# A change to a kernel

A Trainium2 kernel in raw Bass. Each change is traced through the code before it is run; then its result is given, and at the end why.

## The inputs

From the reference program:

~~~python
D_MODEL = 2048
BATCH = 1
SEQ = 256
DEPTH = 1
N_MIXERS = 3
PLE_DIM = 256
NORM_EPS = 1e-6
NEG_INF = -1e30
TINY = 1e-30
Q_BLOCK = 128
N_BUCKETS = 32
BUCKET_MAX_DIST = 2048
N_BIAS_HEADS = 16
LRU_WIDTH = D_MODEL
LRU_BLOCKS = 8
LRU_BLOCK_W = LRU_WIDTH // LRU_BLOCKS
CONV_W = 4
LRU_C = 8.0
DIL_PATTERNS = ((128, 1), (512, 4), (2048, 16))
N_DIL = len(DIL_PATTERNS)
DIL_HEADS = 16
DIL_HEAD_DIM = 64
DIL_WIDTH = DIL_HEADS * DIL_HEAD_DIM
DIL_IN_COLS = N_DIL * 3 * DIL_WIDTH + DIL_WIDTH
NSA_HEADS = 16
NSA_KV_GROUPS = 4
NSA_REP = NSA_HEADS // NSA_KV_GROUPS
NSA_HEAD_DIM = 128
NSA_WIDTH = NSA_HEADS * NSA_HEAD_DIM
NSA_KV_WIDTH = NSA_KV_GROUPS * NSA_HEAD_DIM
CMP_BLOCK = 32
CMP_STRIDE = 16
CMP_HIDDEN = 512
SEL_BLOCK = 64
SEL_TOPK = 16
WIN = 512
SEL_QCHUNK = 16
FORCE_BONUS = 1e4
NSA_SPLITS = (NSA_WIDTH,) + (NSA_KV_WIDTH,) * 6 + (3 * NSA_HEADS, NSA_WIDTH)
NSA_IN_COLS = sum(NSA_SPLITS)
N_BRANCHES = 3
POOL_WINDOWS = (2, 4, 8, 16)
N_POOL_GROUPS = 4
def setup_inputs(seed=0):
    out = dict(first_inputs(seed))
    for name, value in second_inputs(seed + 1).items():
        if name != "x":
            out[name + "_2"] = value
    return out
def setup_inputs(seed=0):
    import zlib
    import numpy as np
    out = dict(_drawn_inputs(seed))
    spreads = {}
    factors = {'a_b_r': 32.078, 'a_b_i': 8.0, 'pool_scale_2': 3.157, 'rel_bias_2': 2.752}
    for name, (base, spread) in spreads.items():
        noise = np.random.default_rng([zlib.crc32(name.encode()), seed]).standard_normal(out[name].shape)
        drawn = base * np.exp(spread * noise) if base else spread * noise
        out[name] = jnp.asarray(drawn.astype(out[name].dtype))
    for name, factor in factors.items():
        out[name] = (out[name] * factor).astype(out[name].dtype)
    return out
~~~

## The kernel

This version passes the check below. Parts that the changes do not touch are left out, as marked.

~~~python
from contextlib import ExitStack
import numpy as np
import concourse.bass as bass
from concourse import mybir
F32 = mybir.dt.float32
F32R = mybir.dt.float32r
BF16 = mybir.dt.bfloat16
ALU = mybir.AluOpType
ACT = mybir.ActivationFunctionType
AX_X = mybir.AxisListType.X
P = 128
T = 256
D = 2048
KT = D // P
EPS = 1e-6
CONV_W = 4
LRU_C = 8.0
PLE = 256
POOL_WINDOWS = (2, 4, 8, 16)
# ... lines 20 to 22 left out
HEADS = 8
HD = 128
KV_HEADS = 2
GROUP = HEADS // KV_HEADS
IDX_HEADS = 16
IDX_DIM = 64
# ... lines 29 to 38 left out
WCOLS = 1024
CHUNK = 512
N_STAGE = 4
N_SPLIT = 4
AHEAD = N_SPLIT - 1
C_POOL, C_UCONV, C_CGATE, C_BGATE, C_Q, C_KV, C_QI, C_KI, C_WI = (
    0, 1024, 2048, 3072, 4096, 5120, 5632, 6656, 6720)
TAIL = IDX_DIM + IDX_HEADS
# ... lines 47 to 50 left out
VEC_COLS = 0
# ... lines 52 to 56 left out
CST_COLS = 3 * P + 4 * PAD_POOL + 1
def shape_constants():
    cst = np.zeros((P, CST_COLS), np.float32)
    cst[:, 0:P] = np.eye(P)
    cst[:, P:2 * P] = np.eye(P)[::-1]
    cst[0:IDX_DIM, 2 * P:3 * P] = np.tile(np.eye(IDX_DIM), 2)
# ... lines 63 to 75 left out
class Queue:
    def __init__(self, done):
        self.items = []
        self.done = done
        self.count = 0
    def put(self, make, after=(), signal=True):
        if signal:
            self.count += 1
        self.items.append((make, [t for t in after if t is not None], (self.done, 1) if signal else None))
        return (self.done, self.count) if signal else None
    def put_dma(self, make, sem, after=()):
        sem[1] += 16
        self.items.append((make, [t for t in after if t is not None], (sem[0], 16)))
        return (sem[0], sem[1])
    def play(self, engine):
        seen = {}
        for make, after, inc in self.items:
            for sem, value in after:
                if seen.get(sem.name, 0) < value:
                    engine.wait_ge(sem, value)
                    seen[sem.name] = value
            if make is None:
                continue
            ins = make(engine)
# ... lines 100 to 107 stand in the diff
def build(nc, x_in, p_in, vec_in, cst_in, ahead_in, onehot_in, table_in, rev_dram,
          ple_proj, ple_gate, a_in, a_r, a_i, a_out, w_in, w_tail, pool_w, w_branch, w_gate, w_out, w_up, w_down,
          out):
    with ExitStack() as ctx:
        def sem(name):
            return ctx.enter_context(nc.semaphore(name))
        cursor = [(nc.sbuf_base + 63) // 64 * 64]
# ... lines 115 to 124 left out
        stage = fixed("stage", [P, N_STAGE, WCOLS])
        w_hi = fixed("w_hi", [P, N_SPLIT, WCOLS], F32R)
        w_lo = fixed("w_lo", [P, N_SPLIT, WCOLS], F32R)
        vec = fixed("vec", [P, VEC_COLS])
        cst = fixed("cst", [P, CST_COLS])
        ones = fixed("ones", [P, P])
        ident_b = fixed("ident_b", [P, P], BF16)
        tmp = [fixed(f"tmp{i}", [P, 2 * T]) for i in range(4)]
# ... lines 133 to 141 left out
        dummy = fixed("dummy", [P, 1])
# ... lines 143 to 146 left out
        def pair(name, kts, offset, offset_lo=None):
            lo_at = offset + kts * T * 4 if offset_lo is None else offset_lo
            return at(name + "_hi", [P, kts, T], F32R, offset), at(name + "_lo", [P, kts, T], F32R, lo_at)
        u1_hi, u1_lo = pair("u1", KT, region_a)
# ... lines 151 to 160 left out
        xb = at("xb", [P, 4, T + CONV_W - 1], F32, o)
# ... lines 162 to 164 left out
        xc = at("xc", [P, 4, T], F32, o + 2048)
# ... lines 166 to 171 left out
        bias = at("bias", [P, HEADS, T], F32, region_c)
# ... lines 173 to 189 left out
        gates = at("gates", [P, 4, T], F32, o + 14336)
# ... lines 191 to 193 left out
        conv_y = at("conv_y", [P, 4, T], F32, y_base + 4096)
        conv_u = at("conv_u", [P, 4, T], F32, y_base + 8192)
        d_hi = at("d_hi", [P, 4, T], F32R, y_base + 12288)
        acc = [[ctx.enter_context(nc.psum_tensor(f"acc{s}{b}", [P, 2, T], F32)) for b in range(2)] for s in range(2)]
        misc = [ctx.enter_context(nc.psum_tensor(f"misc{i}", [P, 2 * T], F32)) for i in range(4)]
        sp_q = Queue(None)
        scalar = Queue(sem("scalar_done"))
# ... lines 201 to 207 stand in the diff
        bias_in = [sem("bias_in"), 0]
        out_done = [sem("out_done"), 0]
        def act(out, in_, func, after=(), bias=None, scale=None, accum=None):
            kw = {}
            if bias is not None:
                kw["bias"] = bias
            if scale is not None:
                kw["scale"] = scale
            if accum is not None:
                kw["accum_out"] = accum
            return scalar.put(lambda e: e.activation(out, in_, func, **kw), after)
        def tt(out, a, b, op, after=()):
            return vector.put(lambda e: e.tensor_tensor(out, a, b, op), after)
        def ts(out, a, s1, s2, op0, op1, after=()):
            if s2 is None:
                return vector.put(lambda e: e.tensor_scalar(out, a, s1, None, op0), after)
            return vector.put(lambda e: e.tensor_scalar(out, a, s1, s2, op0, op1), after)
        def stt(out, a, s, b, op0, op1, after=()):
            return vector.put(lambda e: e.scalar_tensor_tensor(out=out, in0=a, scalar=s, in1=b, op0=op0, op1=op1), after)
        def vec_do(make, after=()):
            return vector.put(make, after)
        def mm(out, lhs, rhs, start, stop, after=(), signal=False):
            return tensor.put(lambda e: e.matmul(out, lhs, rhs, start=start, stop=stop, skip_group_check=True),
                              after, signal)
        def v_of(name, i):
            return vec[:, VEC[name][0] + i:VEC[name][0] + i + 1]
        def c_of(name):
            return cst[:, CST[name][0]:CST[name][0] + CST[name][1]]
        def as32(ap):
            return ap.bitcast(F32)
        def split(hi, lo, src, after=()):
            t_hi = act(hi, src, ACT.Copy, after)
            return tt(lo, src, as32(hi), ALU.subtract, [t_hi])
        tiles = []
# ... lines 242 to 247 stand in the diff
                fn()
            else:
                job(now[0] + delay, fn)
        def job(step, fn):
            jobs.setdefault(step, []).append(fn)
# ... lines 253 to 279 stand in the diff
        def chunk_tiles(s, w, c0, act_hi, act_lo, ready, kts, k0=0):
            got_tiles = []
            per = WCOLS // CHUNK
            for i in range(0, kts, per):
# ... lines 284 to 303 stand in the diff
            chunk_no[0] += 1
            tiles.extend(chunk_tiles(s, w, c0, act_hi, act_lo, ready, kts, k0))
            job(len(tiles) - 1, lambda: epilogue(s))
        def chunk_pair(first, second, between=None):
            sets = (chunk_no[0] % 2, (chunk_no[0] + 1) % 2)
            chunk_no[0] += 2
            a, b = (chunk_tiles(s, *q_[:5], q_[6]) for s, q_ in zip(sets, (first, second)))
            for n, tile in enumerate(t_ for pair_ in zip(a, b) for t_ in pair_):
                if between and n == between[0]:
                    between[1]()
                tiles.append(tile)
            job(len(tiles) - 2, lambda: first[5](sets[0]))
            job(len(tiles) - 1, lambda: second[5](sets[1]))
        def block_tile(w, n0, banks, act_hi, act_lo, needs, epilogue):
            src = w[n0:n0 + 2].rearrange("b (k p) d -> p (b k) d", p=P)
            def products(hi, lo):
                got = []
                for b in range(2):
                    for e in range(2):
                        for kk in range(2):
                            kt = 2 * b + kk
                            c = kt * 256 + e * P
                            o_ = banks[b][:, e, :]
                            wh, wl = hi[:, c:c + P], lo[:, c:c + P]
                            got += [(o_, wh, act_hi[:, kt, :], kk == 0 and e == 0, False),
# ... lines 329 to 335 stand in the diff
        norm = {}
        misc_free = [None] * 4
        tmp_free = [[] for _ in range(4)]
        def flat(ap):
            return ap.rearrange("p k t -> p (k t)")
        def both(rstd):
            return rstd[:, :].unsqueeze(1).broadcast_to([P, 2, T])
        def square_sums(bank, parts, after, first=True, last=True):
            todo = [(part, t_) for part in parts for t_ in range(TOK_TILES)]
            for i, (part, t_) in enumerate(todo):
                t = mm(misc[bank][:, T + t_:T + t_ + 1], part[:, t_ * P:(t_ + 1) * P], ones[:, 0:1],
                       first and i == 0, last and i >= len(todo) - TOK_TILES, list(after) + [misc_free[bank]],
                       signal=i == len(todo) - 1)
            return t
        def rms(bank, after):
            t = act(rstd_col[:, :], misc[bank][:, T:T + TOK_TILES], ACT.Sqrt, after, bias=c_of("eps"), scale=1.0 / D)
            t = vec_do(lambda e: e.reciprocal(rstd_col[:, :], rstd_col[:, :]), [t])
            t = tt(rstd_diag[:, :, :], c_of("ident").unsqueeze(1).broadcast_to([P, TOK_TILES, P]),
                   rstd_col[:, :].unsqueeze(2).broadcast_to([P, TOK_TILES, P]), ALU.mult, [t])
            return mm(misc[bank][:, 0:T], ones[:, :], flat(rstd_diag[:, :, :]), True, True, [t], signal=True)
        def rms_u(after, readers):
            t = act(rstd_u[:, :], misc[0][:, 0:T], ACT.Copy, [rms(0, after)] + readers)
# ... lines 358 to 364 stand in the diff
                t = stt(lo[:, kt + d, :], x[:, kt + d, :], v_of(gain, kt + d), as32(hi[:, kt + d, :]), ALU.mult,
                        ALU.subtract, [got[d]])
# ... lines 367 to 381 stand in the diff
                t = tt(z_, z2_, e_, ALU.mult, [t])
                tt(z2_, z_, z_, ALU.mult, [t])
                state["series"] = vec_do(lambda e: e.memset(s_, 1.0 / 17), [])
            def term(odd):
                t = tt(s_, s_, z2_, ALU.mult, [state["series"]])
                state["series"] = ts(s_, s_, 1.0 / odd, None, ALU.add, None, [t])
            def result():
                t = tt(s_, s_, z_, ALU.mult, [state["series"]])
                t = ts(e_, lam, -1.0, 0.0, ALU.mult, ALU.max, [t])
                t = stt(z_, s_, 2.0, e_, ALU.mult, ALU.add, [t])
                t = ts(decay, z_, LRU_C, None, ALU.mult, None, [t])
                state["decay"] = ts(neg_decay, z_, -LRU_C, None, ALU.mult, None, [t])
            job(step, argument)
            odds = range(15, 0, -2)
            for n, odd in enumerate(odds):
                job(step + 1 + n, lambda odd=odd: term(odd))
            job(step + 1 + len(odds), result)
        decay, neg_decay = sp[:, 2, :], sp[:, 3, :]
        u1_ready = {}
        state = {}
        sq = {"t": None}
# ... lines 403 to 409 stand in the diff
            if j == 0:
                sq["t"] = vec_do(lambda e: e.tensor_copy(squares[:, :], b[:, :]), [t])
            else:
                sq["t"] = tt(squares[:, :], squares[:, :], b[:, :], ALU.add, [t, sq["t"]])
# ... lines 414 to 420 stand in the diff
            job(j + 3, lambda j=j: first_squares(j))
        job(12, first_rms)
        softplus(16)
        xc_ready, h_ready, xb_free = {}, {}, {}
        def xb_epilogue(c):
            def go(s):
                got = [tt(xb[:, 2 * b:2 * b + 2, CONV_W - 1:], acc[s][b][:, :, :], both(rstd_u), ALU.mult,
                          [tile_done[-1], state["rstd0"], t_xb_pad] + xb_free.get(c - 1, [])) for b in range(2)]
                evacuated(s, got)
                state["xb", c] = got
                if c == 0:
# ... lines 432 to 457 stand in the diff
                           [tile_done[-1]] + h_ready.get(c - 1, []), bias=v_of(name, 4 * c + j)) for j in range(4)]
                misc_free[n] = misc_free[n + 1] = got[3]
                state[key] = got[3]
                if key == "i":
                    state["xc_read"] = tile_done[-1]
                    plan_scan(c)
            banks = [misc[n + b][:, :].rearrange("p (k t) -> p k t", k=2) for b in range(2)]
            block_tile(w, 2 * c, banks, xc_hi, xc_lo, lambda: [xc_ready[c], misc_free[n], misc_free[n + 1]], go)
        def plan_scan(c):
            def decays():
                for j in range(4):
                    act(a_buf[:, j, :], r_buf[:, j, :], ACT.Exp, [state["r"], state["decay"]],
                        scale=neg_decay[:, 4 * c + j:4 * c + j + 1])
            def tanhs():
                for j in range(4):
                    state["a"] = act(t_buf[:, j, :], r_buf[:, j, :], ACT.Tanh, [state["xc_read"]],
                                     scale=decay[:, 4 * c + j:4 * c + j + 1])
# ... lines 475 to 497 left out
        def gate_epilogue(c):
            def go(s):
                ys = [y[:, 4 * c + 2 * b:4 * c + 2 * b + 2, :] for b in range(2)]
                got = [tt(ys[b], acc[s][b][:, :, :], both(rstd_u), ALU.mult, [tile_done[-1], state["rstd0"]])
                       for b in range(2)]
# ... lines 503 to 528 left out
        def add_squares(src, after, first):
            t = act(tmp[2][:, :], src, ACT.Square, list(after) + tmp_free[2])
            if first:
                sq["t"] = vec_do(lambda e: e.tensor_copy(squares[:, :], tmp[2][:, :]), [t, sq["t"]])
            else:
                sq["t"] = tt(squares[:, :], squares[:, :], tmp[2][:, :], ALU.add, [t, sq["t"]])
            tmp_free[2] = [sq["t"]]
            return t
        def all_squares():
            return [squares[:, 0:T], squares[:, T:2 * T]]
        def y_gained(s, b, c, gain, after):
            for d in range(2):
                kt = 4 * c + 2 * b + d
                t = act(y[:, kt, :], acc[s][b][:, d, :], ACT.Copy, after, scale=v_of(gain, kt))
            return t
        def y_epilogue(c, gain):
            def go(s):
                got = []
                for b in range(2):
                    y_gained(s, b, c, gain, [tile_done[-1], y_ready.get(KT // 2 - 1)])
                    got.append(add_squares(flat(acc[s][b][:, :, :]), [], c == 0 and b == 0))
                evacuated(s, got)
# ... lines 551 to 561 stand in the diff
                t_rstd = rms(1, [t_sum])
                got = [y_gained(s, b, 3, gain, []) for b in range(2)]
                state["y"] = got[1]
                evacuated(s, got)
                then(t_rstd)
            return go
        def residual_pair(j, t_rstd, after=()):
            b = tmp[j % 2]
            row = misc[1][:, 0:T].unsqueeze(1).broadcast_to([P, 2, T])
            t = tt(b[:, :].rearrange("p (k t) -> p k t", k=2), y[:, 2 * j:2 * j + 2, :], row, ALU.mult,
                   [t_rstd] + list(after) + tmp_free[j % 2])
            misc_free[1] = t
            t = tt(flat(x[:, 2 * j:2 * j + 2, :]), flat(x[:, 2 * j:2 * j + 2, :]), b[:, :], ALU.add, [t])
            tmp_free[j % 2] = [t]
# ... lines 576 to 578 left out
        def load_p():
            state["p32"] = scalar.put_dma(lambda e: e.dma_start(p32[:, :], p_in), p_in_sem, [tile_done[-1], y_ready[7]])
# ... lines 581 to 589 left out
        p_in_sem = [sem("p_in"), 0]
# ... lines 591 to 651 left out
        def bias_rev():
            t = mm(misc[1][0:HEADS, 0:REV], table[:, :], onehot[:, :], True, True, [state["late"], misc_free[1]],
                   signal=True)
# ... lines 655 to 660 left out
        def tail_chunk(epilogue):
            s = chunk_no[0] % 2
            chunk_no[0] += 1
            per = KT // 2
            for k0 in range(0, KT, per):
                src = w_tail[:, k0:k0 + per, :]
                def products(hi, lo, k0=k0):
                    got = []
                    for dk in range(per):
                        kt = k0 + dk
                        c = slice(dk * TAIL, (dk + 1) * TAIL)
                        o_ = acc[s][0][0:TAIL, 0, :]
                        xh, xl = u2_hi[:, kt, :], u2_lo[:, kt, :]
                        got += [(o_, hi[:, c], xh, kt == 0, False), (o_, hi[:, c], xl, False, False),
                                (o_, lo[:, c], xh, False, kt == KT - 1)]
# ... lines 676 to 682 stand in the diff
            t = tt(kiwi[0:TAIL, :], acc[s][0][0:TAIL, 0, :], rstd_u[0:TAIL, :], ALU.mult,
                   [tile_done[-1], state["rstd2"]] + tmp_free[3])
            evacuated(s, [t])
            def spread():
                t1 = mm(misc[1][:, 0:T], cst[0:IDX_DIM, CST["twice"][0]:CST["twice"][0] + P], kiwi[0:IDX_DIM, :],
                        True, True, [t, misc_free[1]], signal=True)
                for t_ in range(TOK_TILES):
                    t2 = mm(misc[2][:, t_ * IDX_HEADS:(t_ + 1) * IDX_HEADS], kiwi[0:TAIL, t_ * P:(t_ + 1) * P],
                            cst[0:TAIL, IDX_DIM:TAIL], True, True, [t, misc_free[2]], signal=True)
                tmp_free[3] = [t2]
                state["ki"] = misc_free[1] = act(ki[:, :], misc[1][:, 0:T], ACT.Copy, [t1])
                state["wi"] = misc_free[2] = act(wi[:, :, :].rearrange("p t h -> p (t h)"),
                                                 misc[2][:, 0:TOK_TILES * IDX_HEADS], ACT.Copy, [t2],
                                                 scale=IDX_HEADS ** -0.5)
            soon(1, spread)
        def copy_epilogue(dst, j0, key, scale=1.0):
# ... lines 699 to 704 left out
        def kv_chunk():
            s = chunk_no[0] % 2
            chunk_no[0] += 1
            for i in range(0, KT, 2):
                src = w_in[i * P:(i + 2) * P, C_KV:C_KV + CHUNK].rearrange("(k p) n -> p k n", p=P)
                def products(hi, lo, i=i):
                    got = []
                    for dk in range(2):
                        kt = i + dk
                        xh, xl = u2_hi[:, kt, :], u2_lo[:, kt, :]
                        for j in range(KV_HEADS):
                            c = dk * CHUNK + j * HD
                            o_ = acc[s][0][:, j, :]
                            wh, wl = hi[:, c:c + HD], lo[:, c:c + HD]
                            got += [(o_, wh, xh, kt == 0 and j == 0, False), (o_, wh, xl, False, False),
                                    (o_, wl, xh, False, kt == KT - 1)]
                        for t_ in range(TOK_TILES):
                            c = dk * CHUNK + KV_HEADS * HD
                            o_ = acc[s][1][:, t_, :]
                            tok = slice(t_ * P, (t_ + 1) * P)
                            wh, wl = hi[:, c:c + KV_HEADS * HD], lo[:, c:c + KV_HEADS * HD]
# ... lines 726 to 732 stand in the diff
                for t_ in range(TOK_TILES):
                    t2 = act(v[:, t_, :], acc[s][1][:, t_, :], ACT.Copy, [tile_done[-1], state["rstd2"]],
                             scale=rstd_col[:, t_:t_ + 1])
                evacuated(s, [t1, t2])
                state["k"], state["v"] = t1, t2
            job(len(tiles) - 1, epilogue)
# ... lines 739 to 742 left out
        def score_dots(n, t_, heads, nk):
            for i, h in enumerate(heads):
                bank = score_banks(n)[h % 2]
                lo_p = (h % 2) * IDX_DIM
                tok = mm(misc[bank][:, i // 2 * nk:(i // 2 + 1) * nk],
                         qi[lo_p:lo_p + IDX_DIM, h // 2, t_ * P:(t_ + 1) * P],
                         ki[lo_p:lo_p + IDX_DIM, 0:nk], True, True, [state["qi"], state["ki"], misc_free[bank]],
                         signal=i == len(heads) - 1)
# ... lines 751 to 766 left out
        def topk_round(t_, r, nk):
            src = score[:, t_, 0:nk] if r == 0 else left[:, 0:nk]
# ... lines 769 to 774 left out
        def a_logits(n, t_, heads, nk):
            for i, h in enumerate(heads):
                o_ = misc[1][:, i * nk:(i + 1) * nk]
# ... lines 778 to 781 left out
                tok = mm(o_, ident_b[:, :], mask[:, t_, 0:nk], False, True, [state["mask"], state["identb"]],
                         signal=i == len(heads) - 1)
# ... lines 784 to 805 left out
        def a_turn(n, t_, heads, nk):
            for b in range(4):
                dst, src = misc[2][:, b * P:(b + 1) * P], prob[n % 2][:, b * P:(b + 1) * P]
                tok = tensor.put(lambda e, dst=dst, src=src: e.transpose(dst, src, c_of("ident")),
                                 [unit[n], misc_free[2]], b == 3)
# ... lines 811 to 817 left out
        def a_values(n, t_, heads, nk):
            kb = nk // P
            for i, h in enumerate(heads):
                g = h // GROUP
                for b in range(kb):
                    tok = mm(misc[3][:, i * P:(i + 1) * P], v[:, b, g * HD:(g + 1) * HD],
                             prob_t[n % 2][:, i * kb + b, :], b == 0, b == kb - 1, [unit[n], state["v"], misc_free[3]],
                             signal=i == len(heads) - 1 and b == kb - 1)
            unit["prob_t_free", n % 2] = tok
            unit[n] = tok
        def a_out_split(n, t_, heads, nk):
            g, h0 = len(heads), heads[0]
            src = misc[3][:, 0:g * P].rearrange("p (g q) -> p g q", g=g)
            hi, lo = (b_[:, h0:h0 + g, t_ * P:(t_ + 1) * P] for b_ in (o_hi, o_lo))
# ... lines 832 to 834 left out
        def plan_attention(step):
            n = 0
            for t_, per, nk in ((0, 4, P), (1, 2, T)):
                for h in range(0, IDX_HEADS, per):
                    hh = list(range(h, h + per))
                    for d, fn in enumerate((score_dots, score_relu, score_add)):
# ... lines 841 to 849 left out
                    step += 1
                job(step - 1, lambda t_=t_, nk=nk: topk_mask(t_, nk))
            units = [(0, list(range(h, h + 4)), P) for h in range(0, HEADS, 4)] + \
                    [(1, list(range(h, h + 2)), T) for h in range(0, HEADS, 2)]
            stages = (a_logits, a_max, a_exp, a_norm, a_turn, a_turned, a_values, a_out_split)
            return units, stages, step
# ... lines 856 to 862 stand in the diff
        tail_chunk(tail_epilogue)
        score_step = len(tiles) + 1
        for c in range(2):
            chunk(w_in, C_Q + c * CHUNK, u2_hi, u2_lo, ready_u2, copy_epilogue(q, 4 * c, "q", HD ** -0.5), KT)
        kv_chunk()
        kv_end = len(tiles) - 1
        units, stages, attn_step = plan_attention(score_step)
        attn_step = max(attn_step, kv_end) + 1
        order = [units[2], units[3], units[0], units[4], units[5], units[1]]
        n_units = len(order)
        GAP = 3
        for n, (t_, hh, nk) in enumerate(order):
            for d, fn in enumerate(stages):
# ... lines 876 to 899 left out
        def window_sums(c, g, t):
            w_ = POOL_WINDOWS[2 * c + g]
            window["src"], window["t"], window["n"] = pool_u[:, 2 * g:2 * g + 2, :], t, 0
            def double(have):
                n, src, t = window["n"], window["src"], window["t"]
                dst = tmp[n % 2][:, :].rearrange("p (k t) -> p k t", k=2)
# ... lines 906 to 1014 left out
        mix = {}
        def gate_chunk(n, c):
            def go(s):
# ... lines 1018 to 1020 left out
                def sigmoids():
                    for j in range(4):
                        t = act(gates[:, j, :], gates[:, j, :], ACT.Sigmoid, [got[j // 2]],
                                bias=v_of("b_gate", n * KT + 4 * c + j))
# ... lines 1025 to 1027 left out
        def up_chunk(n, c, hi, lo, k0, ready):
            def go(s):
                got = []
                for b in range(2):
                    j = 4 * c + 2 * b
                    g = flat(gates[:, 2 * b:2 * b + 2, :])
                    ys = flat(y[:, j:j + 2, :])
                    if n == 0:
                        got.append(tt(ys, flat(acc[s][b][:, :, :]), g, ALU.mult,
                                      [tile_done[-1], mix["gates"], mix["y_free"]]))
# ... lines 1038 to 1040 left out
                                  [tile_done[-1], mix["gates"]] + tmp_free[b]))
# ... lines 1042 to 1065 left out
        attn_needed = len(tiles) - 4 * 4 - 3 * 8
        assert attn_step + GAP * n_units + 8 < attn_needed
        def ready_mix(kt):
            return [mix["mixed", kt // 2]]
        for c in range(3):
            chunk(w_out, c * CHUNK, mix_hi, mix_lo, ready_mix, y_epilogue(c, "gain1"), KT)
            if c == 1:
                job(len(tiles) - 1, load_sqrt)
        u3_ready = {}
        def after_out(t_rstd):
# ... lines 1076 to 1085 stand in the diff
        chunk(w_out, 3 * CHUNK, mix_hi, mix_lo, ready_mix, y_last("gain1", after_out), KT)
        hid_ready = {}
        def up_epilogue(c):
            n0 = 2 * (c % 2)
            buf = tmp[n0:n0 + 2]
            def go(s):
                got = []
                for b in range(2):
                    got.append(stt(buf[b][:, :].rearrange("p (k t) -> p k t", k=2), acc[s][b][:, :, :], 0.0,
                                   both(rstd_u), ALU.max, ALU.mult, [tile_done[-1], state["rstd3"]] + tmp_free[n0 + b]))
                evacuated(s, got)
                low_of = {}
                def hidden():
                    for b in range(2):
                        j = 4 * c + 2 * b
                        t = act(buf[b][:, :], buf[b][:, :], ACT.Square, [got[b]])
                        low_of[b] = act(flat(hid_hi[:, j:j + 2, :]), buf[b][:, :], ACT.Copy, [t])
                def lows():
                    for b in range(2):
                        j = 4 * c + 2 * b
                        t = tt(flat(hid_lo[:, j:j + 2, :]), buf[b][:, :], as32(flat(hid_hi[:, j:j + 2, :])),
                               ALU.subtract, [low_of[b]])
                        tmp_free[n0 + b] = [t]
                        hid_ready[j // 2] = t
                soon(1, hidden)
                soon(2, lows)
            return go
        def down_epilogue(half, c):
            def go(s):
                if half == 0:
                    got = [act(flat(y[:, 4 * c + 2 * b:4 * c + 2 * b + 2, :]), flat(acc[s][b][:, :, :]), ACT.Copy,
                               [tile_done[-1]] + [misc_free[1]]) for b in range(2)]
# ... lines 1118 to 1128 stand in the diff
                            soon(2, lambda: y_gain3(c, b, [t]))
                        soon(b + 1, squares_and_gain)
                evacuated(s, got)
                if c == 3:
                    finish(got)
            return go
        def y_gain3(c, b, after):
            for d in range(2):
                kt = 4 * c + 2 * b + d
                state["y_gained", 2 * c + b] = act(y[:, kt, :], y[:, kt, :], ACT.Copy, after, scale=v_of("gain3", kt))
        def finish(got):
            t_sum = square_sums(1, all_squares(), [sq["t"]], True, False)
            squared = []
            for b in range(2):
                n = 2 + b
                t = act(tmp[n][:, :], flat(y[:, 12 + 2 * b:14 + 2 * b, :]), ACT.Square, [got[b]] + tmp_free[n])
                t_sum = square_sums(1, [tmp[n][:, 0:T], tmp[n][:, T:2 * T]], [t], False, b == 1)
# ... lines 1146 to 1153 left out
            sp_q.items.append((None, [(out_done[0], out_done[1])], None))
        hidden_kt = MLP // 2 // P
        for half in range(2):
            ups = [(w_up, half * (MLP // 2) + c * CHUNK, u3_hi, u3_lo, lambda kt: [u3_ready[kt // 2]],
                    up_epilogue(c), KT) for c in range(MLP // 2 // CHUNK)]
            if half == 0:
                chunk_pair(*ups[:2])
            for c in range(2 if half == 0 else 0, len(ups)):
                chunk(*ups[c])
            rows = w_down[half * (MLP // 2):(half + 1) * (MLP // 2), :]
            for c in range(4):
                chunk(rows, c * CHUNK, hid_hi, hid_lo, lambda kt: [hid_ready[kt // 2]],
                      down_epilogue(half, c), hidden_kt)
                if (half, c) == (1, 1):
                    job(len(tiles), load_sqrt)
        for n in range(0, N_STAGE, 2):
# ... lines 1170 to 1175 stand in the diff
            if n % 2 == 0:
                first_gain(n // 2)
            split_tile(n)
        step = 0
        while step < len(tiles) or any(s_ >= step for s_ in jobs):
            if step + AHEAD < len(tiles):
                split_tile(step + AHEAD)
            if step < len(tiles):
# ... lines 1184 to 1190 left out
        def _(e):
            sp_q.play(e)
# ... lines 1193 to 1201 left out
def kernel(**inputs):
# ... lines 1203 to 1206 left out
    get = {k_: _np.asarray(v_) for k_, v_ in inputs.items()}
# ... lines 1208 to 1222 left out
    cst, ahead, onehot = shape_constants()
# ... lines 1224 to 1244 left out
    got = _run(nc, [arrays], core_ids=[0]).results[0]["out_dram"]
    return _np.ascontiguousarray(got.transpose(2, 1, 0)).reshape(1, T, D)
~~~

## The check

Each version is built for the chip and then run in the instruction-level simulator with its race detector on. The run must end, and the outputs must be finite and agree with the reference within bounds. A version can fail by a data race, a semaphore race, a deadlock, NaN or inf, wrong values, a read of memory that it has not written, or a refusal by the build. The simulator fills memory that was never written with NaN and refuses most reads of bytes that still belong to an earlier tile. The race detector takes semaphore waits and drains, with what follows from them, as order. Queue order serves between TensorE's matmuls and transposes, except in the row-tile case below; on another engine it does not order a compute instruction's write after an earlier compute instruction's read, whatever the distance. It also counts as data races, when nothing orders them, two engines on one PSUM bank and 32-partition quadrant, reads included; two matmuls from different row tiles of one tiling mode into one bank and quadrant; and two Pool instructions in which different Q7 cores both read or both write the same 16 partitions, the cores being counted from each operand's start partition. A wait on an engine's compute instruction covers its earlier compute instructions. Most reads of SBUF or PSUM bytes last written under another tensor's name are refused, padding included.

## Change 1, to the kernel above

~~~diff
--- before.py
+++ after.py
@@ -100,8 +100,9 @@
             if inc:
                 ins.then_inc(inc[0], inc[1])
 class Tile:
-    def __init__(self, loads, cols, products, needs):
-        self.loads = loads
+    def __init__(self, src, ks, cols, products, needs):
+        self.src = src
+        self.ks = ks
         self.cols = cols
         self.products = products
         self.needs = needs
@@ -201,7 +202,9 @@
         vector = Queue(sem("vector_done"))
         tensor = Queue(sem("tensor_done"))
         stage_in = [[sem(f"stage_in{i}"), 0] for i in range(N_STAGE)]
-        const_in = [sem("const_in"), 0]
+        second_half_in = [sem("second_half_in"), 0]
+        vec_loaded = [sem("vec_loaded"), 0]
+        cst_loaded = [sem("cst_loaded"), 0]
         x_in_sem = [[sem(f"x_in{i}"), 0] for i in range(KT // 2)]
         late_in = [sem("late_in"), 0]
         rev_out = [sem("rev_out"), 0]
@@ -242,6 +245,8 @@
         jobs = {}
         tile_done = []
         split_done = {}
+        first_half_split = {}
+        half_done = [None]
         now = [0]
         def soon(delay, fn):
             if delay == 0:
@@ -253,27 +258,40 @@
         def load_tile(n):
             slot = n % N_STAGE
             before = [split_done[n - N_STAGE]] if n >= N_STAGE else []
-            for (a, b), shape_k, src in tiles[n].loads:
-                dst = stage[:, slot, a:b].rearrange("p (k n) -> p k n", k=shape_k)
-                sp_q.put_dma(lambda e, dst=dst, src=src: e.dma_start(dst, src), stage_in[slot], before)
-            tiles[n].landed = (stage_in[slot][0], stage_in[slot][1])
+            ks, cols, src = tiles[n].ks, tiles[n].cols, tiles[n].src
+            halves = [slice(0, ks // 2), slice(ks // 2, ks)] if n == 0 else [slice(0, ks)]
+            dst = stage[:, slot, 0:cols].rearrange("p (k n) -> p k n", k=ks)
+            tiles[n].landed = []
+            for i, half in enumerate(halves):
+                tiles[n].landed.append(sp_q.put_dma(lambda e, half=half: e.dma_start(dst[:, half, :], src[:, half, :]),
+                                                    stage_in[slot] if i == 0 else second_half_in, before))
         def split_tile(n):
             slot, buf, cols = n % N_STAGE, n % N_SPLIT, tiles[n].cols
             free = [tile_done[n - N_SPLIT]] if n >= N_SPLIT else []
-            src = stage[:, slot, 0:cols]
-            hi = w_hi[:, buf, 0:cols]
-            t_hi = act(hi, src, ACT.Copy, [tiles[n].landed] + free)
-            split_done[n] = tt(w_lo[:, buf, 0:cols], src, as32(hi), ALU.subtract, [t_hi])
+            halves = [(0, cols // 2), (cols // 2, cols)] if n == 0 else [(0, cols)]
+            for landed, (a, b) in zip(tiles[n].landed, halves):
+                src = stage[:, slot, a:b]
+                hi = w_hi[:, buf, a:b]
+                t_hi = act(hi, src, ACT.Copy, [landed] + free)
+                split_done[n] = tt(w_lo[:, buf, a:b], src, as32(hi), ALU.subtract, [t_hi])
+                first_half_split.setdefault(n, split_done[n])
             if n + N_STAGE < len(tiles):
                 load_tile(n + N_STAGE)
         def multiply_tile(n):
             buf = n % N_SPLIT
             tile = tiles[n]
-            after = [split_done[n]] + tile.needs()
             products = tile.products(w_hi[:, buf, :], w_lo[:, buf, :])
+            half = len(products) // 2
             for i, (out_, lhs, rhs, start, stop) in enumerate(products):
-                token = mm(out_, lhs, rhs, start, stop, after, signal=i == len(products) - 1)
-                after = ()
+                after = []
+                if i == 0:
+                    after = [first_half_split[n]] + tile.needs()
+                elif i == half:
+                    after = [split_done[n]]
+                if i == half - 1:
+                    half_done[0] = mm(out_, lhs, rhs, start, stop, after, signal=True)
+                else:
+                    token = mm(out_, lhs, rhs, start, stop, after, signal=i == len(products) - 1)
             tile_done.append(token)
         bank_free = [[], []]
         chunk_no = [0]
@@ -284,20 +302,22 @@
                 src = w[i * P:(i + per) * P, c0:c0 + CHUNK].rearrange("(k p) n -> p k n", p=P)
                 def products(hi, lo, i=i):
                     got = []
-                    for dk in range(per):
+                    order = [(dk, j) for dk in range(per) for j in range(CHUNK // P)]
+                    if i + per == kts:
+                        order.sort(key=lambda o: o[1])
+                    for dk, j in order:
                         kt = i + dk
-                        for j in range(CHUNK // P):
-                            c = dk * CHUNK + j * P
-                            o_ = acc[s][j // 2][:, j % 2, :]
-                            wh, wl = hi[:, c:c + P], lo[:, c:c + P]
-                            xh, xl = act_hi[:, k0 + kt, :], act_lo[:, k0 + kt, :]
-                            got += [(o_, wh, xh, kt == 0 and j % 2 == 0, False), (o_, wh, xl, False, False),
-                                    (o_, wl, xh, False, kt == kts - 1)]
+                        c = dk * CHUNK + j * P
+                        o_ = acc[s][j // 2][:, j % 2, :]
+                        wh, wl = hi[:, c:c + P], lo[:, c:c + P]
+                        xh, xl = act_hi[:, k0 + kt, :], act_lo[:, k0 + kt, :]
+                        got += [(o_, wh, xh, kt == 0 and j % 2 == 0, False), (o_, wh, xl, False, False),
+                                (o_, wl, xh, False, kt == kts - 1)]
                     return got
                 def needs(i=i):
                     return (list(bank_free[s]) if i == 0 else []) + \
                         [t for dk in range(per) for t in ready(k0 + i + dk)]
-                got_tiles.append(Tile([((0, WCOLS), per, src)], WCOLS, products, needs))
+                got_tiles.append(Tile(src, per, WCOLS, products, needs))
             return got_tiles
         def chunk(w, c0, act_hi, act_lo, ready, epilogue, kts, k0=0):
             s = chunk_no[0] % 2
@@ -329,7 +349,7 @@
                                     (o_, wh, act_lo[:, kt, :], False, False),
                                     (o_, wl, act_hi[:, kt, :], False, kk == 1)]
                 return got
-            tiles.append(Tile([((0, WCOLS), 4, src)], WCOLS, products, needs))
+            tiles.append(Tile(src, 4, WCOLS, products, needs))
             job(len(tiles) - 1, epilogue)
         def evacuated(s, tokens):
             bank_free[s] = list(tokens)
@@ -358,7 +378,7 @@
             misc_free[0] = t
             return t
         def load_sqrt():
-            act(dummy[:, :], c_of("eps"), ACT.Sqrt, [t_const])
+            act(dummy[:, :], c_of("eps"), ACT.Sqrt, [(cst_loaded[0], 16)])
         def gained_split(kt, gain, hi, lo, after):
             got = [act(hi[:, kt + d, :], x[:, kt + d, :], ACT.Copy, after, scale=v_of(gain, kt + d)) for d in range(2)]
             for d in range(2):
@@ -367,15 +387,15 @@
             return t
         def load_x(j):
             sp_q.put_dma(lambda e: e.dma_start(x[:, 2 * j:2 * j + 2, :], x_in[:, 2 * j:2 * j + 2, :]), x_in_sem[j])
-        for d_, s_ in [(vec[:, :], vec_in), (cst[:, :], cst_in)]:
-            t_const = scalar.put_dma(lambda e, d_=d_, s_=s_: e.dma_start(d_, s_), const_in)
+        t_vec = scalar.put_dma(lambda e: e.dma_start(vec[:, :], vec_in), vec_loaded)
         t_ones = vec_do(lambda e: e.memset(ones[:, :], 1.0))
+        act(dummy[:, :], ones[:, 0:1], ACT.Copy, [t_ones])
         t_xb_pad = vec_do(lambda e: e.memset(xb[:, :, 0:CONV_W - 1], 0.0))
         def softplus(step):
             lam = vec[:, VEC["lam"][0]:VEC["lam"][0] + KT]
             e_, z_, z2_, s_ = (sp[:, i, :] for i in range(4))
             def argument():
-                t = act(e_, lam, ACT.Abs, [t_const])
+                t = act(e_, lam, ACT.Abs, [t_vec])
                 t = act(e_, e_, ACT.Exp, [t], scale=-1.0)
                 t = ts(z_, e_, 2.0, None, ALU.add, None, [t])
                 t = vec_do(lambda e: e.reciprocal(z2_, z_), [t])
@@ -403,7 +423,7 @@
         def ready_u(kt):
             return [u1_ready[kt // 2]]
         def first_gain(j):
-            u1_ready[j] = gained_split(2 * j, "norm_pre", u1_hi, u1_lo, [(x_in_sem[j][0], 16), t_const])
+            u1_ready[j] = gained_split(2 * j, "norm_pre", u1_hi, u1_lo, [(x_in_sem[j][0], 16), t_vec])
         def first_squares(j):
             b = tmp[j % 4]
             t = act(b[:, :], flat(x[:, 2 * j:2 * j + 2, :]), ACT.Square, [(x_in_sem[j][0], 16)] + tmp_free[j % 4])
@@ -414,7 +434,7 @@
             tmp_free[j % 4] = [sq["t"]]
         def first_rms():
             t = square_sums(0, all_squares(), [sq["t"], t_ones])
-            state["rstd0"] = rms_u([t], [])
+            state["rstd0"] = rms_u([t, (cst_loaded[0], 16)], [])
         for j in range((AHEAD + 1) // 2, KT // 2):
             job(2 * j - AHEAD, lambda j=j: first_gain(j))
         for j in range(KT // 2):
@@ -432,26 +452,26 @@
                     plan_conv(0, 1)
             return go
         def plan_conv(c, delay):
-            for j in range(4):
-                soon(delay + j, lambda j=j: conv(c, (j,)))
+            for n in range(4):
+                js, taps = ((0, 1), (2, 3))[n // 2], ((0, 1), (2, 3))[n % 2]
+                soon(delay + n, lambda js=js, taps=taps: conv(c, js, taps))
             def conv_split():
                 xc_ready[c] = split(flat(xc_hi[:, :, :]), flat(xc_lo[:, :, :]), flat(xc[:, :, :]),
                                     xb_free[c] + [state.get("xc_read"), state.get("t_buf_free")])
             soon(delay + 4, conv_split)
-        def conv(c, js):
-            got = state["xb", c]
-            toks = {}
-            for i in range(CONV_W):
+        def conv(c, js, taps):
+            for i in taps:
                 for j in js:
                     kt = 4 * c + j
                     w_ = v_of("a_conv_w", kt * CONV_W + i)
                     if i == 0:
-                        toks[j] = ts(xc[:, j, :], xb[:, j, 0:T], w_, v_of("a_conv_b", kt), ALU.mult, ALU.add,
-                                     [got[j // 2], state.get("xc_free")])
+                        state["conv", j] = act(xc[:, j, :], xb[:, j, 0:T], ACT.Identity,
+                                               [state["xb", c][j // 2], state.get("xc_free")],
+                                               bias=v_of("a_conv_b", kt), scale=w_)
                     else:
-                        toks[j] = stt(xc[:, j, :], xb[:, j, i:i + T], w_, xc[:, j, :], ALU.mult, ALU.add,
-                                      [toks[j]])
-            xb_free[c] = [toks[js[-1]]]
+                        state["conv", j] = stt(xc[:, j, :], xb[:, j, i:i + T], w_, xc[:, j, :], ALU.mult, ALU.add,
+                                               [state["conv", j]])
+            xb_free[c] = [state["conv", js[-1]]]
         def recurrence_gate(buf, w, name, key, n, c):
             def go():
                 got = [act(buf[:, j, :], banks[j // 2][:, j % 2, :], ACT.Sigmoid,
@@ -551,11 +571,11 @@
             return go
         def y_last(gain, then):
             def go(s):
-                t_tile = tile_done[-1]
+                t_banks = [half_done[0], tile_done[-1]]
                 t_sum = square_sums(1, all_squares(), [sq["t"]], True, False)
                 for b in range(2):
                     n = 2 + b
-                    t = act(tmp[n][:, :], flat(acc[s][b][:, :, :]), ACT.Square, [t_tile] + tmp_free[n])
+                    t = act(tmp[n][:, :], flat(acc[s][b][:, :, :]), ACT.Square, [t_banks[b]] + tmp_free[n])
                     t_sum = square_sums(1, [tmp[n][:, 0:T], tmp[n][:, T:2 * T]], [t], False, b == 1)
                     tmp_free[n] = [t_sum]
                 sq["t"] = t_sum
@@ -676,7 +696,7 @@
                     return got
                 def needs(k0=k0):
                     return (list(bank_free[s]) if k0 == 0 else []) + [t for d in range(per) for t in ready_u2(k0 + d)]
-                tiles.append(Tile([((0, per * TAIL), per, src)], per * TAIL, products, needs))
+                tiles.append(Tile(src, per, per * TAIL, products, needs))
             job(len(tiles) - 1, lambda: epilogue(s))
         def tail_epilogue(s):
             kiwi = tmp[3][:, 0:T]
@@ -726,7 +746,7 @@
                             got += [(o_, xh[:, tok], wh, kt == 0 and t_ == 0, False), (o_, xl[:, tok], wh, False, False),
                                     (o_, xh[:, tok], wl, False, kt == KT - 1)]
                     return got
-                tiles.append(Tile([((0, WCOLS), 2, src)], WCOLS, products,
+                tiles.append(Tile(src, 2, WCOLS, products,
                                   lambda i=i: (list(bank_free[s]) if i == 0 else []) + ready_u2(i)))
             def epilogue(s=s):
                 t1 = tt(k[:, :, :], acc[s][0][:, :, :], both(rstd_u), ALU.mult, [tile_done[-1]])
@@ -856,7 +876,7 @@
         chunk_pair(*((w_in, C_QI + c * CHUNK, u2_hi, u2_lo, ready_u2, copy_epilogue(qi, 4 * c, "qi"), KT)
                      for c in range(2)))
         def make_identb():
-            state["identb"] = vec_do(lambda e: e.tensor_copy(ident_b[:, :], c_of("ident")), [t_const])
+            state["identb"] = vec_do(lambda e: e.tensor_copy(ident_b[:, :], c_of("ident")), [(cst_loaded[0], 16)])
         job(len(tiles) - 7, bias_table)
         job(len(tiles) - 5, make_identb)
         job(len(tiles) - 3, bias_rev)
@@ -1076,10 +1096,21 @@
             state["rstd_y3"] = t_rstd
             for j in range(KT // 2):
                 soon(3 * j // 2, lambda j=j: residual3(j))
-                soon(3 * j // 2 + 2, lambda j=j: add_squares(flat(x[:, 2 * j:2 * j + 2, :]), [u3_ready[j]], j == 0))
+                if j < KT // 4:
+                    soon(3 * j // 2 + 2,
+                         lambda j=j: add_squares(flat(x[:, 2 * j:2 * j + 2, :]), [u3_ready[j]], j == 0))
+                else:
+                    soon(3 * j // 2 + 1, lambda j=j: late_squares(j))
             soon(13, norm3)
+        def late_squares(j):
+            n = 2 + j % 2
+            if j == KT // 4:
+                square_sums(0, all_squares(), [sq["t"]], True, False)
+            t = act(tmp[n][:, :], flat(x[:, 2 * j:2 * j + 2, :]), ACT.Square, [u3_ready[j]] + tmp_free[n])
+            state["sums3"] = square_sums(0, [tmp[n][:, 0:T], tmp[n][:, T:2 * T]], [t], False, j == KT // 2 - 1)
+            tmp_free[n] = [state["sums3"]]
         def norm3():
-            state["rstd3"] = rms_u([square_sums(0, all_squares(), [sq["t"]])], [mix["gates"]])
+            state["rstd3"] = rms_u([state["sums3"]], [mix["gates"]])
         def residual3(j):
             t = residual_pair(j, state["rstd_y3"], [state["y"]] if j >= 6 else [])
             u3_ready[j] = gained_split(2 * j, "gain2", u3_hi, u3_lo, [t])
@@ -1118,11 +1149,12 @@
                     evacuated(s, got)
                     mix["half0", c] = got[1]
                     return
+                t_banks = [half_done[0], tile_done[-1]]
                 got = []
                 for b in range(2):
                     j = 4 * c + 2 * b
                     ys = flat(y[:, j:j + 2, :])
-                    got.append(tt(ys, flat(acc[s][b][:, :, :]), ys, ALU.add, [tile_done[-1], mix["half0", c]]))
+                    got.append(tt(ys, flat(acc[s][b][:, :, :]), ys, ALU.add, [t_banks[b], mix["half0", c]]))
                     if c < 3:
                         def squares_and_gain(b=b, ys=ys):
                             t = add_squares(ys, [got[b]], c == 0 and b == 0)
@@ -1170,6 +1202,7 @@
             load_x(n // 2)
             load_tile(n)
             load_tile(n + 1)
+        sp_q.put_dma(lambda e: e.dma_start(cst[:, :], cst_in), cst_loaded)
         for j in range(N_STAGE // 2, KT // 2):
             load_x(j)
         for n in range(AHEAD):
~~~

### Trace

1. Hunks in order.
- `Tile` takes `src, ks` instead of `loads`.
- Semaphores `second_half_in`, `vec_loaded` and `cst_loaded` replace `const_in`.
- Dicts `first_half_split` and `half_done` are added.
- `load_tile`/`split_tile` cut tile 0 into two halves; `multiply_tile` gains a mid-tile signal.
- `chunk_tiles` sorts the products of a chunk's last tile by `j`.
- The other `Tile(...)` calls are adapted.
- `load_sqrt`, `first_rms` and `make_identb` wait on `cst_loaded`; `first_gain` and `softplus` wait on `t_vec`; an early `dummy` ACTIVATE is added.
- `conv` is split by taps, with tap 0 on ScalarE.
- `y_last` and `down_epilogue` read bank 0 after `half_done`.
- `late_squares` accumulates the last four squares in `misc[0]`.
- The `cst` load moves to the SP queue.

2. Tile 0 load. `ks = 2`, so the halves are k slices 0:1 and 1:2. `dst` views stage slot 0, columns 0:1024, as [P, 2, 512], so the halves are columns 0:512 and 512:1024. `split_tile` uses `(0, cols // 2), (cols // 2, cols)`, the same columns. First half: `stage_in[0]` reaches 16; second half: `second_half_in` reaches 16. Each has its own semaphore, so neither wait can be filled by the other DMA. Tile 4 takes `stage_in[0]` to 32 and is issued after `split_done[0]`, the second subtract, which follows both copies and the first subtract. No overwrite of unread bytes. `dst` and `src` are locals of each call and `half` is bound as a default.

3. Other tiles: `halves = [slice(0, ks)]`, one DMA. Block tiles: ks 4, 1024 columns. Tail: ks 8, 8*80 = 640 columns. kv: ks 2. Shapes agree with their `src`.

4. `multiply_tile(0)`. There are 24 products and `half = 12`. Tile 0 is the last tile only if kts were 2, so the order is dk 0 (products 0–11), then dk 1. Products 0–11 read columns 0:512, covered by `first_half_split[0]`; product 12 waits `split_done[0]`. For n>0 `setdefault` stores the only split token. `needs()` stays at product 0. Index 11 gets `signal=True`, index 23 sets `token`. kv and tail tiles also have 24 products; `token` is always assigned. Tensor counts come from `put`, so they stay consistent.

5. Does `half_done` mean that bank 0 is complete? In a last tile the stable sort gives (0,0),(1,0),(0,1),(1,1),(0,2),(1,2),(0,3),(1,3). The first four entries are 12 products, all into `acc[s][0]`. The remaining 12 write only `acc[s][1]`. Each acc tensor is [P, 2, 256] fp32 = 2 KiB, one bank, so a reader of bank 0 does not share a bank with the running matmuls. The Trainium skill's PSUM page places the collision hazard at bank × quadrant; these banks differ. MATMULs complete in program order, per the TensorE page, so the signal covers earlier tiles. Start flags: the products with `kt == 0 and j % 2 == 0` come first in their bank, in a re-sorted tile too, so bits are not cleared mid-group.

6. Are `half_done[0]` and `tile_done[-1]` those of the chunk's own last tile? Both consumers run as the job at `len(tiles) - 1`, directly in `go(s)`, and `tile_done[-1]` already relies on that position. In `y_last`, `y_gained(s, b, 3, gain, [])` has no wait, but both Square ACTIVATEs on the same queue already waited on each bank's token, so that read follows the matmuls. In `down_epilogue` the VectorE adds wait per bank; `evacuated(s, got)` holds both. That closes it.

7. Constants. Does anything read `vec` or `cst` before it lands? `vec`: the first ScalarE reader is `first_gain` with `t_vec`; VectorE's `stt` waits `got[d]`, which follows. `cst`: `rms_u([t, (cst_loaded[0], 16)], [])` puts the wait on the Sqrt that reads `eps`. VectorE's read of `ident` in `rms` follows the reciprocal, which follows that Sqrt. Later printed TensorE readers follow `rstd0` transitively. The SP queue reaches the cst DMA behind loads with no waits (tiles 0–3 have `before = []`), so no cycle arises. Whether left-out lines still name `t_const` cannot be seen.

8. `dummy`: ScalarE writes it early, reading `ones` after `t_ones`. `load_sqrt` writes it again; among printed calls the first is far later, after ScalarE has waited on VectorE results that followed later ScalarE work. Nothing printed reads it.

9. Conv, c = 0. n=0: taps 0,1 for j 0,1; n=1: taps 2,3 for j 0,1; n=2 and n=3 the same for j 2,3. All 16 (j, tap) pairs occur once and tap 0 comes first. Identity with `scale=w_`, `bias=conv_b` gives xb*w+b, the old tensor_scalar; the ScalarE page allows per-partition pointers for both. Tap 0 waits `state["xb", c][j // 2]`, and the pad memset is an earlier VectorE instruction. Tap 1 waits the ACTIVATE and tap 2 waits tap 1 through `state["conv", j]`.

10. Overwrite of `xb` by the next epilogue: `xb_free[c]` ends as the tap-3 token of j=3. Its chain includes the ACTIVATE for j=3, which covers the ACTIVATEs for j=0..2. `conv_split` at delay+4 waits the same token, so all four xc rows are written.

11. Overwrite of `xc` by the new ScalarE writer for c ≥ 1: readers are the split's copy on ScalarE, its subtract on VectorE, and readers in left-out scan code. The wait is `state.get("xc_free")`, whose setter is left out. If it is a VectorE token behind the scan's read, it covers the subtract and, through `t_hi`, the copy. Rows 1 and 3 are now first written one step earlier, which would matter only if the token were updated row by row. The printed lines do not show that.

12. `late_squares`. Residuals run at steps 0,1,3,4,6,7,9,10; `add_squares` for j=0..3 at 2,3,5,6; late ones for j=4..7 at 7,8,10,11; `norm3` at 13. Each late step is one after its residual, so `u3_ready[j]` exists. At 7, `squares` holds j 0..3 and `sq["t"]` is that sum. `square_sums(0, ..., True, False)` starts the group once; later calls pass `False`. Both columns T and T+1 accumulate, the second having its bit cleared by that start. No printed user of `misc[0]` falls between 7 and 13: `residual_pair` reads `misc[1]`. The rms matmul with start comes after the Sqrt has read the sums.

13. tmp buffers: j=4,6 use `tmp[2]`, j=5,7 `tmp[3]`, each waiting `tmp_free[n]` and then leaving the tensor token as a list. `up_epilogue(1)` takes those. `squares` is next written in the down epilogue, after VectorE waited `rstd3`, which follows every square sum on TensorE. The reuse of `rstd_col` follows the VectorE read through `u3_ready`; `rstd_diag` follows its matmul because `residual_pair` waits `t_rstd`.

14. Weighing: no printed line leads to a failure. The riskiest new access is the VectorE or ScalarE read of `acc[s][0]` while the tile still multiplies, closed by `order.sort(key=lambda o: o[1])` with the signal at `half - 1`. Remaining doubt lies with the hidden `xc_free`. The forecast is a pass.

Verdict before the run: it passes the check (chance of passing: 85 in 100).

### Result

The version passed the check.

## Why change 1 passed

A near version failed with a semaphore race:

~~~text
SemaphoreRace: Activation (I-1525) waits for semaphore $103 stage_in0 >= 16, which can be met by SP (I-133) (incremented it to 16) and also by SP (I-134) (incremented it to 32): on hardware the wait may pass after either.
~~~

From that version to this one (the hunks that bear on the fault; 5 others are left out):

~~~diff
--- before.py
+++ after.py
@@ -202,4 +203,5 @@
         tensor = Queue(sem("tensor_done"))
         stage_in = [[sem(f"stage_in{i}"), 0] for i in range(N_STAGE)]
+        second_half_in = [sem("second_half_in"), 0]
         vec_loaded = [sem("vec_loaded"), 0]
         cst_loaded = [sem("cst_loaded"), 0]
@@ -257,25 +259,21 @@
             slot = n % N_STAGE
             before = [split_done[n - N_STAGE]] if n >= N_STAGE else []
-            loads = tiles[n].loads
-            if n == 0:
-                (a, b), k_, src = loads[0]
-                loads = [((h * b // 2, (h + 1) * b // 2), k_ // 2, src[:, h * k_ // 2:(h + 1) * k_ // 2, :])
-                         for h in range(2)]
-            for (a, b), shape_k, src in loads:
-                dst = stage[:, slot, a:b].rearrange("p (k n) -> p k n", k=shape_k)
-                sp_q.put_dma(lambda e, dst=dst, src=src: e.dma_start(dst, src), stage_in[slot], before)
-            tiles[n].landed = (stage_in[slot][0], stage_in[slot][1])
+            ks, cols, src = tiles[n].ks, tiles[n].cols, tiles[n].src
+            halves = [slice(0, ks // 2), slice(ks // 2, ks)] if n == 0 else [slice(0, ks)]
+            dst = stage[:, slot, 0:cols].rearrange("p (k n) -> p k n", k=ks)
+            tiles[n].landed = []
+            for i, half in enumerate(halves):
+                tiles[n].landed.append(sp_q.put_dma(lambda e, half=half: e.dma_start(dst[:, half, :], src[:, half, :]),
+                                                    stage_in[slot] if i == 0 else second_half_in, before))
         def split_tile(n):
             slot, buf, cols = n % N_STAGE, n % N_SPLIT, tiles[n].cols
             free = [tile_done[n - N_SPLIT]] if n >= N_SPLIT else []
             halves = [(0, cols // 2), (cols // 2, cols)] if n == 0 else [(0, cols)]
-            for i, (a, b) in enumerate(halves):
-                landed = (tiles[n].landed[0], tiles[n].landed[1] - 16 * (len(halves) - 1 - i))
+            for landed, (a, b) in zip(tiles[n].landed, halves):
                 src = stage[:, slot, a:b]
                 hi = w_hi[:, buf, a:b]
                 t_hi = act(hi, src, ACT.Copy, [landed] + free)
                 split_done[n] = tt(w_lo[:, buf, a:b], src, as32(hi), ALU.subtract, [t_hi])
-                if i == 0:
-                    first_half_split[n] = split_done[n]
+                first_half_split.setdefault(n, split_done[n])
             if n + N_STAGE < len(tiles):
                 load_tile(n + N_STAGE)
~~~

The easiest place to break is tile 0's two-half load. Both halves are put on the SP queue with `before = []`, so no wait orders one completion against the other, and each half has its own ScalarE copy waiting for it.

The line that keeps this right is `stage_in[slot] if i == 0 else second_half_in`. The first half alone takes `stage_in[0]` to 16; the second half alone takes `second_half_in` to 16. The next increment of `stage_in[0]` is tile 4's load, issued only after `split_done[0]`, which follows both copies.

The near version put both halves on `stage_in[slot]` and computed the first wait as `tiles[n].landed[1] - 16 * (len(halves) - 1 - i)`, which is 32 - 16 = 16. The message shows this: Activation (I-1525) waits for `stage_in0 >= 16`, which SP (I-133) or SP (I-134) can meet.

The rule comes from the message. The Trainium skill's DMA page agrees: two DMAs in flight that share one semaphore can fill a wait before the first has fully landed, so each in-flight buffer needs its own. On a chip the near version could therefore split stale bytes (not run).

The early bank 0 read holds too: `order.sort(key=lambda o: o[1])` puts all 12 bank 0 products first.

The trace in hindsight. The forecast was right. Step 2 decided it: "Each has its own semaphore, so neither wait can be filled by the other DMA." That is the very point on which the near version failed, although step 14 ranked the early read of `acc[s][0]` as riskier. The recounts agree: 24 products per tile, 12 of them for bank 0 in a chunk's tile, residuals at 0, 1, 3, 4, 6, 7, 9, 10, and late squares at 7, 8, 10, 11. One slip: step 1 calls `half_done` a dict, but it is a one-element list, `[None]`; no later step rests on that. Step 11 rested on the left-out setter of `xc_free`, and step 7 left open whether hidden lines still name `t_const`; the pass settles both for the check, not for the chip.

To carry over. When one load is cut into two DMAs in flight together with a wait for each half, check that no wait's value can be reached by the other half's increments; give each half its own semaphore.
